# A change to a kernel

A Trainium2 kernel in raw Bass. Each change is traced through the code before it is run; then its result is given, and at the end why.

## The inputs

From the reference program:

~~~python
D_MODEL = 1024
BATCH = 1
SEQ = 512
DEPTH = 2
DEC_BATCH = 8
DEC_SEQ = 1
PAST_LEN = 2048
PAGE_SIZE = 128
MIX_HALF = D_MODEL // 2
SC_WIDTH = MIX_HALF
SC_K = 3
GLA_HEADS = 4
GLA_DV = MIX_HALF // GLA_HEADS
GLA_DK = GLA_DV // 2
GLA_RANK = 16
GLA_TAU = 16.0
GLA_CHUNK = 16
FOX_HEADS = 8
FOX_HD = MIX_HALF // FOX_HEADS
Q_BLOCK = 128
FOX_BIAS_LO = 3.0
FOX_BIAS_HI = 12.0
CF_WIDTH = MIX_HALF
CF_K = 31
D_FF = ((8 * D_MODEL + 3 * 256 - 1) // (3 * 256)) * 256
DN_ALPHA = (2 * DEPTH) ** 0.25
DN_BETA = (8 * DEPTH) ** -0.25
EPS = 1e-5
AB_SPLITS = (SC_WIDTH, SC_WIDTH, SC_WIDTH, GLA_HEADS * GLA_DK, GLA_HEADS * GLA_DK, GLA_HEADS * GLA_DV, GLA_HEADS * GLA_DV, GLA_RANK)
CD_SPLITS = (FOX_HEADS * FOX_HD, FOX_HEADS * FOX_HD, FOX_HEADS * FOX_HD, FOX_HEADS, CF_WIDTH, CF_WIDTH)
F32 = jnp.float32
kernel_name = 'hybrid_conv_gla_fox_conformer_step'
~~~

The reference program's inputs, by name, type and shape:

~~~text
x_prompt: float32 [1, 512, 1024]
x_sample: float32 [8, 1, 1024]
state_conv_a: float32 [8, 2, 512]
state_gla: float32 [8, 4, 64, 128]
cache_k: float32 [160, 128, 8, 64]
cache_v: float32 [160, 128, 8, 64]
cache_logf: float32 [160, 128, 8]
state_conv_d: float32 [8, 30, 512]
page_table: int32 [8, 16]
ab_w_in: float32 [1024, 3088]
ab_conv_w: float32 [3, 512]
gla_w_gate2: float32 [16, 256]
gla_b_gate: float32 [256]
gla_norm_g: float32 [128]
ab_w_out: float32 [1024, 1024]
cd_w_in: float32 [1024, 2568]
fox_b_f: float32 [8]
cf_conv_w: float32 [31, 512]
cf_conv_b: float32 [512]
cf_ln_g: float32 [512]
cf_ln_b: float32 [512]
cd_w_out: float32 [1024, 1024]
ffn_w_in: float32 [2, 1024, 5632]
ffn_w_out: float32 [2, 2816, 1024]
ln_g: float32 [2, 2, 1024]
ln_b: float32 [2, 2, 1024]
~~~

## The kernel

This version passes the check below. Parts that the changes do not touch are left out, as marked.

~~~python
from contextlib import ExitStack
import numpy as np
import concourse.bass as bass
from concourse import mybir
F32 = mybir.dt.float32
F32R = mybir.dt.float32r
BF16 = mybir.dt.bfloat16
I32 = mybir.dt.int32
ALU = mybir.AluOpType
ACT = mybir.ActivationFunctionType
AX = mybir.AxisListType.X
P = 128
D = 1024
KD = D // P
# ... lines 15 to 17 left out
HT = T // 2
# ... lines 19 to 24 left out
HALF_KF = KF // 2
# ... lines 26 to 31 stand in the diff
CLAMPED = "VectorE clamps the table to the cache's pages, and the sync engine waits for that"
# ... lines 33 to 42 left out
CD_GROUPS = (CD_Q, CD_GATE, CD_K, CD_GATE, CD_V)
# ... lines 44 to 59 stand in the diff
for _name, _w in _PARAMS:
    PARAM_AT[_name] = _n
    _n += _w
PARAM_COLS = _n
CONST_AT = {"ident": 0, "ones": 128, "later": 256, "scan": 384, "pick": 896, "causal": 904, "rows": 1032, "batch": 1040}
CONST_COLS = 904 + 128 + 8 + 4
IMASK_COLS = LEVELS * 64 + 128
def bass_hybrid_step(nc, A, O):
    with ExitStack() as ctx:
# ... lines 69 to 71 left out
        def sem(name):
            return ctx.enter_context(nc.semaphore(name))
# ... lines 74 to 92 left out
        par = keep("par", [P, PARAM_COLS])
        con = keep("con", [P, CONST_COLS])
        mean = at("mean", [P, T], small[0])
        imask = keep("imask", [P, IMASK_COLS], I32)
        table = keep("table", [1, NB * PAGES], I32)
        ident_b = keep("ident_b", [P, P], BF16)
        causal_b = keep("causal_b", [P, P], BF16)
        o_rstd = small[0]
        rstd = keep("rstd", [P, T])
# ... lines 102 to 111 left out
        tiny = keep("tiny", [P, 16])
# ... lines 113 to 120 left out
        ident = con[:, 0:128]
        ones = con[:, 128:256]
# ... lines 123 to 191 left out
        prob = at("prob", [P, 2, 2, 512], o_xs + 8192)
# ... lines 193 to 197 left out
        ps = ctx.enter_context(nc.psum_tensor("ps", [P, 8, 512], F32))
# ... lines 199 to 214 left out
        ln_part = sem("ln_part")
        ln_added = sem("ln_added")
        ln_middle = sem("ln_middle")
        ln_squared = sem("ln_squared")
# ... lines 219 to 222 left out
        ln_veps = sem("ln_veps")
# ... lines 224 to 229 stand in the diff
        cd_scaled, cd_done = sem("cd_scaled"), sem("cd_done")
# ... lines 231 to 256 left out
        s_ready, neg_max, exp_done, p_ready, p_turned, pt_copied, pv_done, o_evac = (
            sem(n) for n in ("s_ready", "neg_max", "exp_done", "p_ready", "p_turned", "pt_copied", "pv_done", "o_evac"))
# ... lines 259 to 267 left out
        m_part, m_rows, r_ready, past_copied, l_copied = (
            sem(n) for n in ("m_part", "m_rows", "r_ready", "past_copied", "l_copied"))
# ... lines 270 to 272 left out
        PH = {}
# ... lines 274 to 280 left out
        def halves(ap):
            return ap.rearrange("p (h n) -> p h n", h=2)
        @block.sync
        def _(sp):
# ... lines 285 to 333 left out
            def page_slots(first, behind):
                for u in range(first, behind):
# ... lines 336 to 338 left out
                    sp.wait_ge(pages_free, u + 1)
                    for g in range(4):
                        sp.dma_start(pages[:, u % 4, g, :], cache[bass.ds(of_batch[0][4 * (u % 4) + g], 1)].rearrange("o p n -> p (o n)"))\
# ... lines 342 to 348 stand in the diff
            beside = 4 * NB + 4 + sum(VALUES_BEHIND.values())
            page_slots(issued, beside)
            sp.wait_ge(slot_used, SPLIT + PH["cd_in"][0] + TILES_CD)
            sp.dma_start(conv_state[:], A["conv_d_state"]).then_inc(state_in, 16)
# ... lines 353 to 356 left out
            with sp.Fori(0, 11) as i:
                weights("f1_in", i)
# ... lines 359 to 365 stand in the diff
            sp.wait_ge(logf_sent, 16)
            sp.wait_ge(conv_sent, 16)
        @block.scalar
        def _(act):
# ... lines 370 to 422 left out
                m, at = (4 * i + j + 1) * tiles // slots - 1, PARAM_AT["ln_gb"] + 16 * LN_OF[idx]
# ... lines 424 to 470 left out
            def scaled_row(idx, k):
                at = PARAM_AT["ln_gb"] + 16 * LN_OF[idx] + 2 * k
                act.wait_ge(ln_scaled, LN_BASE[idx] + k + 1)
                nc.scalar.activation(x[:, k, :], x[:, k, :], ACT.Identity, bias=par[:, at + 1:at + 2],
                                     scale=par[:, at:at + 1]).then_inc(ln_out, 1)
# ... lines 476 to 486 left out
                product(name, lambda i, j: after_tile(2 * i + j // 2) if j % 2 == 1 else None, peeled=2)
# ... lines 488 to 497 stand in the diff
                    t = gate_0 if first else gate_t
                    at = 2 if first else 0
                    act.wait_ge(gate_scaled, m0 + m + 1)
                    nc.scalar.activation(t[:], t[:], ACT.Silu, bias=wgb[:, at, 1:2]).then_inc(gate_ready, 1)
                def hidden(m, first=False):
# ... lines 503 to 642 left out
            def forget_logits(h):
                act.wait_ge(f_sum, 2 * h + 2)
                nc.scalar.activation(frow[0][:, HT * h:HT * h + HT], ps[:, 4, 0:HT], ACT.Identity,
                                     bias=par_of("b_f", 1)).then_inc(f_read, 1)
# ... lines 647 to 649 left out
            def forget_gates():
                act.wait_ge(f_read, 4)
                link(nc.scalar.activation(frow[1][:], frow[0][:], ACT.Abs))
                link(nc.scalar.activation(frow[1][:], frow[1][:], ACT.Exp, scale=-1.0))
                link(nc.scalar.activation(frow[2][:], frow[1][:], ACT.Ln, bias=1.0))
                nc.scalar.activation(frow[3][:], frow[2][:], ACT.Exp, scale=-1.0).then_inc(f_log, 1)
            def shifted(i, j, done, func=ACT.Identity):
                act.wait_ge(cd_scaled, done + 1)
                dst = pj2[:, CD_GROUPS[i] + j, :]
                nc.scalar.activation(dst, dst, func, bias=wgb[:, 4 * i + j, 1:2]).then_inc(cd_done, 1)
            def gate_shifted(t):
                act.wait_ge(cd_scaled, 4 + 4 * (t // 2) + t + 1)
                dst = pj2[:, CD_GATE + t, :]
                nc.scalar.activation(dst, dst, ACT.Sigmoid, bias=wgb[:, GATE_TILES[t], 1:2]).then_inc(cd_done, 1)
            def score_rows_of(part):
                act.wait_ge(pages_free, 16 * part + 20)
                act.wait_ge(kt_done, part)
                nc.scalar.activation(score_rows[:], ps[:, 5 + 2 * part, :], ACT.Copy).then_inc(ks_copied, 1)
            def cached_exps(part):
                act.wait_ge(s_shifted, part + 1)
# ... lines 670 to 689 stand in the diff
                if i == 0:
# ... lines 691 to 694 left out
                    else:
# ... lines 696 to 702 stand in the diff
                elif i == 2:
# ... lines 704 to 712 stand in the diff
                    scaled_row(1, 2 * j + 1)
# ... lines 714 to 720 left out
            def value_tokens(c):
                act.wait_ge(v_turned, c + 2)
                nc.scalar.activation(vtok2[:, c, :], ps[:, (2, 3, 4, 2)[c], :], ACT.Copy).then_inc(v_tok, 1)
# ... lines 724 to 738 left out
            def conv_out():
                g, b = par_of("cf_g", 4), par_of("cf_lb", 4)
                for k in range(4):
                    act.wait_ge(cv_scaled, k + 1)
                    nc.scalar.activation(pj2[:, CD_GATE + k, :], pj2[:, CD_GATE + k, :], ACT.Silu,
                                         bias=b[:, k:k + 1], scale=g[:, k:k + 1]).then_inc(cv_out, 1)
# ... lines 745 to 747 left out
            def evacuate(pair):
                act.wait_ge(pv_done, 4 * pair + 4)
                nc.scalar.activation(pj2[:, CD_Q + pair, 0:TP], ps[:, 4, :], ACT.Copy).then_inc(o_evac, 1)
            for n in range(STEPS):
# ... lines 752 to 754 left out
# ... lines 755 to 761 stand in the diff
# ... lines 762 to 781 left out
        def _(pool):
# ... lines 783 to 914 left out
# ... lines 915 to 920 stand in the diff
            pe.sem_inc(pages_free, 4)
            def idle_products(count):
                for _ in range(count):
                    nc.tensor.matmul(ps[:, 7, 0:264], q_wide[:, 0, 0:P], q_wide[:].rearrange("p a n -> p (a n)")[:, 0:264], start=True, stop=True)
            pe.wait_ge(dve_own, 1)
            idle_products(5)
# ... lines 927 to 939 left out
            def product(name, split=None, idx=None, ln=None, rows=x_rows, order=range(KD), behind_tile=None, behind_body=None,
                        behind_slot=None, inside=None, within=None):
                s, slots, t, _ = PH[name]
                hi, lo = rows
                end = T if ln is None else TX
                def body(i, first_slots=False, behind=None, within=None):
                    for j in range(4):
# ... lines 947 to 955 left out
                        if name in BLOCKS:
                            par2, tile, first, lastk = j // 2, t // 2 + i, j % 2 == 0, j % 2 == 1
# ... lines 958 to 1020 left out
            def product_halves(name, split, rows, first, behind=None):
                s, _, t, _ = PH[name]
                hi, lo = rows
                for half in range(2):
                    for j in range(4):
                        pe.wait_ge(w_rest, s + 4 * half + j + 1)
                        for t2 in range(2):
# ... lines 1028 to 1030 left out
                            for k in range(4):
                                if j == 0 and t2 == 0:
                                    pe.wait_ge(x_split, split + 4 * half + k + 1)
                                mm = three(out, j % 2, 4 * (first ^ half) + k, 4 * t2 + k, hi, lo, k == 0, k == 3)
                            mm.then_inc(slot_used if t2 else half_done, 1)
                            if half == 0 and behind:
                                behind(2 * j + t2)
            def mean_sums(idx):
# ... lines 1039 to 1047 stand in the diff
                for r in range(2):
                    for h in range(2):
                        mm = nc.tensor.matmul(ps[:, 4 + h, 0:HT], ones, sq[:, r, HT * h:HT * h + HT], start=r == 0, stop=r == 1)
                mm.then_inc(ln_var, 1)
            def sums(idx):
                j, base = LN_OF[idx], LN_BASE[idx]
                pe.wait_ge(ln_part, j + 1)
# ... lines 1055 to 1258 left out
            def turn_scores(part):
                pe.wait_ge(ks_copied, part + 1)
                pe.wait_ge(s_ready_all, part)
                for s in range(4):
                    mm = nc.tensor.transpose(ps[:, 6, P * s:P * s + P], score_rows[:, P * s:P * s + P], ident)
                mm.then_inc(kt_done, 1)
            def scores(n):
                pair, tt = n // 4, UNIT_TILES[n % 4]
                w = P * (tt + 1)
                if n == 0:
                    pe.wait_ge(acc_free[0], PH["cd_in"][2] // 2 + 10 + 1)
# ... lines 1270 to 1276 stand in the diff
                                     pj2[r0:r0 + 64, CD_K + pair, 0:w], start=True, stop=False)
                for h2 in range(2):
                    r0 = 64 * h2 + 32 * (pair % 2)
# ... lines 1280 to 1294 stand in the diff
                for u in range(first, first + VALUES_BEHIND.get(m, 0)):
                    value_slot(u)
                if (i, j) == (1, 1):
                    pe.wait_ge(later_in, 1)
                    pe.wait_ge(ln_centered, LN_BASE[1] + KD)
                    for h in range(2):
# ... lines 1301 to 1303 left out
                        mm = nc.tensor.matmul(out, ones, lf_later[:, 8 * h:8 * h + 8, :].rearrange("p g n -> p (g n)"),
                                              start=False, stop=True)
                    mm.then_inc(later_sum, 1)
                if i == 2 and j % 2 == 0:
# ... lines 1308 to 1327 stand in the diff
                    pe.wait_ge(q_staged, b + 1)
                first, last = b % 4 == 0, b % 4 == 3
                pe.wait_ge(page_in[s], 64 * b + 64)
                for pair in range(4):
                    for g in range(4):
                        mm = nc.tensor.matmul(ps[32 * g:32 * g + 32, 5 + 2 * (b // 4), P * s:P * s + P],
                                              q_wide[:, b % 2, 32 * pair:32 * pair + 32], pages[:, s, g, P * pair:P * pair + P],
                                              start=first and s == 0 and pair == 0, stop=last and s == 3 and pair == 3)
                mm.then_inc(pages_free, 1)
# ... lines 1337 to 1343 left out
            def maxima_cast(part, bank):
                pe.wait_ge(m_diag, part + 1)
                nc.tensor.matmul(ps[:, bank, 256:288], ones[0:32, :], small_b[0:32, 0:32], start=True, stop=True).then_inc(m_cast, 1)
# ... lines 1347 to 1351 left out
            def values_turned(c):
# ... lines 1353 to 1359 left out
                for h in range(4):
# ... lines 1361 to 1372 stand in the diff
            def outputs(n):
                pair, tt = n // 4, UNIT_TILES[n % 4]
# ... lines 1375 to 1417 left out
            used = sum(VALUES_BEHIND.values())
            value_slot(used)
            for c in range(3):
                values_turned(c)
# ... lines 1422 to 1434 stand in the diff
                    value_slot(used)
# ... lines 1436 to 1453 left out
            def deviations_cast():
                pe.wait_ge(root_ready, 3)
                pe.wait_ge(acc_free[1], PH["f1_out"][2] // 2 + 3 + 2)
                for c, t, behind in ((0, 0, P), (1, P, 2 * P), (2, 2 * P, HT), (2, HT, 3 * P), (3, 3 * P, TP), (4, TP, T)):
                    row = t - min(P * c, T - P)
# ... lines 1459 to 1467 stand in the diff
            own = [0]
# ... lines 1469 to 1473 left out
            for free in (acc_free[0], acc_free[1], hid_ready):
                dve.sem_inc(free, 1)
# ... lines 1476 to 1485 left out
            def residual_and_center(name, idx):
                s, slots, t, tiles = PH[name]
                base = LN_BASE[idx]
                done = 0
                for m in range(tiles):
# ... lines 1491 to 1503 left out
                    if m >= 4:
                        first = done
# ... lines 1506 to 1510 left out
                        if m < 7:
                            dve.wait_ge(ln_centered, base + done)
                            if m == 4:
                                link(V.tensor_tensor(rstd[:], x[:, CENTERED[0], :], x[:, CENTERED[1], :], ALU.add))
                                first = 2
                            for i in range(first, done):
                                last = V.tensor_tensor(rstd[:], rstd[:], x[:, CENTERED[i], :], ALU.add)
# ... lines 1518 to 1521 left out
            def residual(name, idx):
# ... lines 1523 to 1525 left out
                for m in range(tiles):
                    dve.wait_ge(slot_used, SPLIT + s + (m + 1) * slots // tiles)
                    V.scalar_tensor_tensor(out=halves(x[:, m, :]), in0=halves(x[:, m, :]), scalar=ALPHA, in1=acc(m),
                                           op0=ALU.mult, op1=ALU.add).then_inc(acc_free[m % 2], 1)
# ... lines 1530 to 1537 stand in the diff
                                        xh[:, :, T:TX].bitcast(F32), ALU.subtract).then_inc(gb_split, 1)
# ... lines 1539 to 1544 stand in the diff
                if m % 2:
# ... lines 1546 to 1552 left out
            def second_halves(name, idx):
                s, _, t, _ = PH[name]
                at = PARAM_AT["ln_gb"] + 16 * LN_OF[idx]
                hi = {0: 2, 1: 3, 3: 5}[idx] * KD
                for m in range(KD):
                    of_half(name, 1, m)
                    dve.wait_ge(acc_free[m % 2], (t + KD + m) // 2 + 1)
                    V.tensor_tensor(halves(x[:, m, :]), halves(x[:, m, :]), acc(m), ALU.add).then_inc(acc_free[m % 2], 1)
# ... lines 1561 to 1568 stand in the diff
                                        xh[:, :, T:TX].bitcast(F32), ALU.subtract).then_inc(gb_split, 1)
# ... lines 1570 to 1575 stand in the diff
            def center(idx, ks):
                for k in ks:
                    V.scalar_tensor_tensor(out=halves(x[:, k, :]), in0=ps[:, 6:8, 0:HT], scalar=-1.0 / D,
                                           in1=halves(x[:, k, :]), op0=ALU.mult, op1=ALU.add).then_inc(ln_centered, 1)
            def add_squares(idx):
                dve.wait_ge(ln_sq, LN_BASE[idx] + KD)
                link(V.tensor_tensor(sq[:, 0:4, :], sq[:, 0:4, :], sq[:, 4:8, :], ALU.add))
                V.tensor_tensor(sq[:, 0:2, :], sq[:, 0:2, :], sq[:, 2:4, :], ALU.add).then_inc(ln_sq_added, 1)
            def inverse_deviation(idx):
                dve.wait_ge(ln_std, LN_OF[idx] + 1)
# ... lines 1586 to 1588 left out
            def mean_taken(dst, j, at, copied, count):
                V.tensor_copy(wgb[:, at, :], ps[:, 2 * j + 1, HT:HT + 2]).then_inc(wgb_ready, 1)
                dve.wait_ge(wgb_ready, copied)
                V.scalar_tensor_tensor(out=halves(dst), in0=halves(mean[:]), scalar=wgb[:, at, 0:1], in1=acc(j),
                                       op0=ALU.mult, op1=ALU.subtract).then_inc(acc_free[j], 1)
                dve.wait_ge(acc_free[j], count)
            def scaled(dst):
                return V.scalar_tensor_tensor(out=dst, in0=dst, scalar=-1.0, in1=rstd[:], op0=ALU.mult, op1=ALU.mult)
            def normalise_last(idx):
                base = LN_BASE[idx]
                dve.wait_ge(ln_squared, 1)
# ... lines 1600 to 1618 stand in the diff
                    dve.wait_ge(x_hi, lo + k + 1)
                    V.tensor_tensor(xl[:, k, 0:T], src(k), xh[:, k, 0:T].bitcast(F32), ALU.subtract).then_inc(x_split, 1)
            def x_rows(k):
                return x[:, k, :]
            def hidden(name, idx):
                s, _, t, _ = PH[name]
# ... lines 1625 to 1770 left out
            def sample_keys(part):
                dve.wait_ge(vb_sum, part + 1)
                for b in range(4 * part, 4 * part + 4):
                    for h2 in range(2):
                        r = slice(64 * h2, 64 * h2 + 64)
                        last = V.tensor_tensor(gla_kv[r, b], ps[r, 4 + b % 4, 0:256].rearrange("p (a v) -> p a v", a=2),
# ... lines 1777 to 1838 left out
            def chunk_state(c):
# ... lines 1840 to 1842 left out
                for hp in range(2):
                    for h2 in range(2):
# ... lines 1845 to 1848 left out
                        else:
                            last = V.scalar_tensor_tensor(out=gla_s[r, c, hp, :], in0=gla_s[r, c - 1, hp, :],
# ... lines 1851 to 1905 left out
            def taken(m):
                dve.wait_ge(slot_used, m + (SPLIT + PH["cd_in"][0] + 1))
                V.tensor_copy(wgb[:, m, :], ps[:, 2 * (m % 2) + 1, HT:HT + 2]).then_inc(wgb_ready, 1)
                dve.wait_ge(wgb_ready, m + (44 + 1))
                if m < 4:
                    V.tensor_scalar(wgb[:, m, 1:2], wgb[:, m, 1:2], 64 ** -0.5, None, ALU.mult)
                V.scalar_tensor_tensor(out=halves(tile_of(m)), in0=halves(mean[:]), scalar=wgb[:, m, 0:1], in1=acc(m),
                                       op0=ALU.mult, op1=ALU.subtract).then_inc(acc_free[m % 2], 1)
            def of_rows(m):
                dst = tile_of(m)
                dve.wait_ge(acc_free[m % 2], m // 2 + (CD0 + 2))
                ins = V.scalar_tensor_tensor(out=dst, in0=dst, scalar=-(64 ** -0.5) if m < 4 else -1.0, in1=rstd[:],
                                             op0=ALU.mult, op1=ALU.mult)
                if m // 4 in (1, 3) and m % 2:
                    link(ins)
                else:
                    ins.then_inc(cd_scaled, 1)
# ... lines 1923 to 1933 left out
            for g in range(PAGES - 3, -1, -1):
# ... lines 1935 to 1944 stand in the diff
                last = V.tensor_copy(qblk[r, :, :, h2], pj2[r, CD_Q:CD_Q + 4, TP:T])
            link(last)
            def stage_query(b):
# ... lines 1948 to 1952 left out
                at_ = 8 * (b % 4)
                V.tensor_copy(wide[:, :, at_:at_ + 2], qblk[:, :, b:b + 1, :].rearrange("p a o c -> p a (o c)")).then_inc(q_staged, 1)
# ... lines 1955 to 1957 left out
            def forget_gates(part):
# ... lines 1959 to 2009 left out
            def taps(count, tiles):
                for _ in range(count):
                    left = [t for t in range(tiles) if tapped[t] < CF_TAPS]
                    if not left:
                        return
                    t = min(left, key=lambda t: (tap_of[t], t))
                    j = tapped[t]
                    out = pj2[:, CD_GATE + t, 0:TP]
                    if j == 0:
                        ins = V.tensor_scalar(out, upad[:, t, 0:TP], wd[:, t, 0:1], par_of("cf_b", 4)[:, t:t + 1], ALU.mult, ALU.add)
                    else:
                        dve.wait_ge(d_tap, tap_of[t])
                        ins = V.scalar_tensor_tensor(out=out, in0=upad[:, t, j:j + TP], scalar=wd[:, t, j:j + 1], in1=out,
                                                     op0=ALU.mult, op1=ALU.add)
                    ins.then_inc(d_tap, 1)
                    taps_issued[0] += 1
                    tapped[t], tap_of[t] = j + 1, taps_issued[0]
# ... lines 2027 to 2030 left out
            def maxima_diagonal(part, bank):
                dve.wait_ge(m_rows, part + 1)
                link(V.tensor_reduce(small_c[0:32, 0:1], ps[0:32, bank, P:2 * P], AX, ALU.max))
                V.tensor_scalar(small_b[0:32, 0:32], ident[0:32, 0:32], small_c[0:32, 0:1], None, ALU.mult).then_inc(m_diag, 1)
            def shift(part, bank):
                dve.wait_ge(m_cast, part + 1)
                rows = sa[:, 32 * part:32 * part + 32]
                V.tensor_tensor(rows, rows, ps[:, bank, 256:288][:, :, None].to_broadcast([P, 32, PAGES + 1]), ALU.subtract)\
                    .then_inc(s_shifted, 1)
            def stage_p(b):
                if b >= 2:
                    dve.wait_ge(pages_free, 4 * b + 32)
                    past_at = 8 * ((b - 2) % 4)
                    V.memset(p_blocks[:, b % 2, :, past_at:past_at + 8], 0.0)
                at_ = 8 * (b % 4)
                V.tensor_copy(p_blocks[:, b % 2, :, at_:at_ + 8],
                              s_all[:, b:b + 1, :, 0:PAGES].rearrange("p o h g -> p g (o h)")).then_inc(p_staged, 1)
            def weight_rest(m):
# ... lines 2049 to 2051 left out
                dve.wait_ge(w_rounded, n + 1)
# ... lines 2053 to 2064 stand in the diff
                    of_rows(4 * i + j)
# ... lines 2066 to 2073 left out
                    if (i, j) == (1, 1):
                        dve.wait_ge(later_sum, 1)
                        V.tensor_copy(decay[:].rearrange("p b h g -> p g (b h)"),
                                      ps[:, 6:8, :].rearrange("p k (g n) -> p (k g) n", g=8)).then_inc(decay_ready, 1)
# ... lines 2078 to 2114 stand in the diff
                    dve.wait_ge(pv_all, part)
# ... lines 2116 to 2131 left out
            def conv_center(h):
                dve.wait_ge(cv_mean, h + 1)
                for k in range(4):
                    row = pj2[:, CD_GATE + k, cols(h)]
                    last = V.scalar_tensor_tensor(out=row, in0=ps[:, 6 - h, 0:HT], scalar=-1.0 / 512, in1=row, op0=ALU.mult, op1=ALU.add)
# ... lines 2137 to 2140 left out
            def sample_outputs():
# ... lines 2142 to 2144 left out
                for h2 in range(2):
# ... lines 2146 to 2150 left out
                    link(V.tensor_tensor(acc_o, of(self_p[r, :]), pj2[r, CD_V:CD_V + 4, TP:T], ALU.mult))
# ... lines 2152 to 2165 stand in the diff
                if n == 9:
# ... lines 2167 to 2169 left out
                if n in STAGED_IN:
                    if STAGED_IN[n] == 4:
                        dve.wait_ge(p_all, 2)
                    stage_p(STAGED_IN[n])
                if n == 13:
# ... lines 2175 to 2184 stand in the diff
            dve.wait_ge(o_evac, 4)
            for k in range(4):
                dve.wait_ge(x_hi, 4 * KD + 1 + k)
                V.tensor_tensor(fox_lo[:, k, :], pj2[:, CD_Q + k, :], fox_hi[:, k, :].bitcast(F32), ALU.subtract).then_inc(x_split, 1)
# ... lines 2189 to 2208 left out
LN_BASE = [0, 8, None, 16, 24]
LN_OF = [0, 1, None, 2, 3]
# ... lines 2211 to 2283 left out
    par = np.zeros((P, PARAM_COLS), np.float32)
# ... lines 2285 to 2336 left out
~~~

## The check

Each version is built for the chip and then run in the instruction-level simulator with its race detector on. The run must end, and the outputs must be finite and agree with the reference within bounds. A version can fail by a data race, a semaphore race, a deadlock, NaN or inf, wrong values, a read of memory that it has not written, or a refusal by the build. The simulator fills memory that was never written with NaN and refuses most reads of bytes that still belong to an earlier tile. The race detector takes semaphore waits and drains, with what follows from them, as order. Queue order serves between TensorE's matmuls and transposes, except in the row-tile case below; on another engine it does not order a compute instruction's write after an earlier compute instruction's read, whatever the distance. It also counts as data races, when nothing orders them, two engines on one PSUM bank and 32-partition quadrant, reads included; two matmuls from different row tiles of one tiling mode into one bank and quadrant; and two Pool instructions in which different Q7 cores both read or both write the same 16 partitions, the cores being counted from each operand's start partition. A wait on an engine's compute instruction covers its earlier compute instructions. Most reads of SBUF or PSUM bytes last written under another tensor's name are refused, padding included.

## Change 1, to the kernel above

~~~diff
--- before.py
+++ after.py
@@ -26,6 +26,8 @@
 ALPHA = float(4 ** 0.25)
 EPS = 1e-5
 GUESS = 3
+POOL_CENTERED = (5, 6, 7)
+POOL_OUT = (2, 5)
 CENTERED = (3, 4, 0, 5, 1, 6, 2, 7)
 CENTERED_AT = {4: (0, 1, 2), 5: (3, 4), 6: (5, 6), 7: (7,)}
 NEG = -1e30
@@ -44,16 +46,17 @@
 GATE_TILES = (4, 6, 12, 14)
 TILES_GATED = {1: (0, 1, 1, 2), 2: (2, 2, 2, 2), 3: (2, 3, 3, 4), 4: (4, 4, 4, 4)}
 STEPS = 16
-TAPS_BESIDE = {(1, 2): 5, (1, 3): 3, (2, 0): 7, (2, 1): 7, (2, 2): 7, (2, 3): 7, (3, 0): 3, (3, 1): 1, (3, 2): 1, (3, 3): 3, (4, 0): 6, (4, 1): 7, (4, 2): 4, (4, 3): 3}
+TAPS_BESIDE = {(1, 2): 5, (1, 3): 3, (2, 0): 7, (2, 1): 7, (2, 2): 7, (2, 3): 7, (3, 0): 3, (3, 1): 2, (3, 2): 4, (3, 3): 4, (4, 0): 1, (4, 1): 7, (4, 2): 4, (4, 3): 3}
 STEP_TAPS = (5, 5, 5, 4, 5, 5, 4, 5, 4, 5, 4, 5, 4, 0, 0, 0)
 CONV_AT = 13
 UNIT_TILES = (3, 0, 2, 1)
-KEYS_BEHIND = {5: 4, 6: 2, 7: 3, 8: 2, 9: 3, 10: 2, 11: 3, 12: 2, 13: 3, 14: 2, 15: 3, 16: 3}
-VALUES_BEHIND = {17: 2, 18: 3, 19: 3}
+KEYS_WITHIN = 4
+KEYS_BEHIND = {5: 1, 6: 3, 7: 3, 8: 2, 9: 3, 10: 3, 11: 2, 12: 3, 13: 3, 14: 2, 15: 3}
+VALUES_BEHIND = {16: 3, 17: 3, 18: 2, 19: 3}
 VALUES_AHEAD = 2
-STEP_VALUES = (1, 2, 1, 3, 1, 2, 1, 3, 1, 2, 1, 3, 1, 0, 0, 0)
-QUERY_BESIDE = {6: 2, 8: 3, 10: 4, 11: 5, 13: 6, 14: 7}
-STAGED_IN = {0: 3, 2: 4, 4: 5, 6: 6, 8: 7}
+STEP_VALUES = (1, 1, 1, 3, 1, 1, 1, 3, 1, 1, 1, 3, 1, 0, 0, 0)
+QUERY_BESIDE = {6: 2, 7: 3, 9: 4, 10: 5, 12: 6, 13: 7}
+STAGED_IN = {2: 4, 4: 5, 6: 6, 8: 7}
 _PARAMS = [("ln_gb", 64), ("conv_a", 12), ("conv_d", 124), ("cf_b", 4), ("cf_g", 4), ("cf_lb", 4),
            ("b_gate", 2), ("norm_g", 1), ("b_f", 1), ("w_r", 256), ("w_gate2", 256)]
 PARAM_AT, _n = {}, 0
@@ -224,6 +227,7 @@
         ln_std = sem("ln_std")
         ln_scaled = sem("ln_scaled")
         ln_out = sem("ln_out")
+        ln_pool = sem("ln_pool")
         ln_sq_added = sem("ln_sq_added")
         gb_hi, gb_split = sem("gb_hi"), sem("gb_split")
         gate_scaled, up_scaled, wgb_ready = sem("gate_scaled"), sem("up_scaled"), sem("wgb_ready")
@@ -342,7 +346,7 @@
                           .then_inc(page_in[u % 4], 16)
             of_batch, issued = [None], 0
             for m in range(TILES_CD - 8 + SPLIT):
-                count = 2 if m < 4 else KEYS_BEHIND[m + 2]
+                count = 3 if m == 3 else 2 if m < 4 else KEYS_BEHIND[m + 2]
                 page_slots(issued, issued + count)
                 issued += count
                 weight_slot("cd_in" if m < TILES_CD - 8 else "cd_out", 2 + m // 4 if m < TILES_CD - 8 else 0, m % 4)
@@ -359,7 +363,10 @@
             with sp.Fori(0, 4) as i:
                 weights("f1_out", i)
             for first, behind in ((0, 2), (2, 4), (4, 6), (6, 7), (7, 8)):
-                sp.wait_ge(ln_out, 3 * KD + behind)
+                by_pool = sum(k < behind for k in POOL_OUT)
+                sp.wait_ge(ln_out, 3 * KD + behind - by_pool)
+                if by_pool:
+                    sp.wait_ge(ln_pool, len(POOL_CENTERED) + by_pool)
                 sp.dma_start(O["y"][:, first:behind, :], x[:, first:behind, :]).then_inc(y_sent, 16)
             sp.wait_ge(y_sent, 80)
             sp.wait_ge(out_sent, 16 * OUT_CD)
@@ -488,10 +495,12 @@
             def normalise_last(idx):
                 act.wait_ge(ln_sum, LN_OF[idx] + 1)
                 nc.scalar.activation(halves(rstd[:]), ps[:, 6:8, 0:HT], ACT.Square).then_inc(ln_squared, 1)
+                nc.scalar.activation(halves(mean[:]), ps[:, 6:8, 0:HT], ACT.Copy, scale=1.0 / D).then_inc(ln_squared, 1)
                 act.wait_ge(token_sum, 3)
                 nc.scalar.activation(small_c[:, 0:5], ps[:, 4, 0:5], ACT.Sqrt, bias=eps_c[:, 0:1], scale=1.0 / D).then_inc(ln_std, 1)
                 for k in range(KD):
-                    scaled_row(idx, k)
+                    if k not in POOL_OUT:
+                        scaled_row(idx, k)
             def gated(name, idx):
                 m0 = 0 if name == "f0_in" else 22
                 def gate(m, first=False):
@@ -670,20 +679,18 @@
                 nc.scalar.activation(s_all[:, 4 * part:4 * part + 4], s_all[:, 4 * part:4 * part + 4], ACT.Exp).then_inc(p_all, 1)
             def exps(n):
                 w, b = P * (UNIT_TILES[n % 4] + 1), n % 2
-                act.wait_ge(neg_max, n + 1)
                 if n >= 2:
                     act.wait_ge(p_turned, n - 1)
                 for h2 in range(2):
-                    last = nc.scalar.activation(prob[:, b, h2, 0:w], ps[:, h2, 0:w], ACT.Exp, bias=tiny[:, 2 * b + h2:2 * b + h2 + 1],
-                                                accum_out=tiny[:, 4 + 2 * b + h2:5 + 2 * b + h2])
-                last.then_inc(exp_done, 1)
+                    act.wait_ge(neg_max, 2 * n + h2 + 1)
+                    nc.scalar.activation(prob[:, b, h2, 0:w], ps[:, h2, 0:w], ACT.Exp, bias=tiny[:, 2 * b + h2:2 * b + h2 + 1],
+                                         accum_out=tiny[:, 4 + 2 * b + h2:5 + 2 * b + h2]).then_inc(exp_done, 1)
             def probabilities(n):
                 w, b = P * (UNIT_TILES[n % 4] + 1), n % 2
-                act.wait_ge(r_ready, n + 1)
                 for h2 in range(2):
-                    last = nc.scalar.activation(prob[:, b, h2, 0:w], prob[:, b, h2, 0:w], ACT.Copy,
-                                                scale=tiny[:, 8 + 2 * b + h2:9 + 2 * b + h2])
-                last.then_inc(p_ready, 1)
+                    act.wait_ge(r_ready, 2 * n + h2 + 1)
+                    nc.scalar.activation(prob[:, b, h2, 0:w], prob[:, b, h2, 0:w], ACT.Copy,
+                                         scale=tiny[:, 8 + 2 * b + h2:9 + 2 * b + h2]).then_inc(p_ready, 1)
             def at_slot(i, j):
                 if (i, j) == (4, 3):
                     exps(0)
@@ -696,7 +703,7 @@
                         for t in range(4):
                             shifted(0, t, t)
                     return
-                if (i, j) == (4, 1):
+                if (i, j) == (4, 0):
                     score_rows_of(1)
                 if i in (1, 3) and j % 2 == 0:
                     gate_shifted(i - 1 + j // 2)
@@ -704,9 +711,9 @@
                     shifted(2, j, 6 + j)
                 elif i == 4:
                     shifted(4, j, 12 + j)
-                if (i, j) == (2, 3):
+                if (i, j) == (2, 2):
                     score_rows_of(0)
-                if (i, j) == (4, 0):
+                if (i, j) == (3, 3):
                     cached_exps(0)
                 if i == 1:
                     scaled_row(1, 2 * j)
@@ -755,7 +762,7 @@
                 if n < STEPS - 1:
                     exps(n + 1)
                     probabilities(n + 1)
-                if n == 1:
+                if n == 0:
                     cached_exps(1)
                 if n in (CONV_AT + 1, CONV_AT + 2):
                     conv_squares(n - CONV_AT - 1)
@@ -915,6 +922,14 @@
             pool.wait_ge(out_sent, 16 * OUT_CD)
             product("f1_in", hidden("f1_in"))
             squares_added("f1_out", 4)
+            pool.wait_ge(ln_squared, 2)
+            for k in POOL_CENTERED:
+                nc.gpsimd.tensor_tensor(x[:, k, :], x[:, k, :], mean[:], ALU.subtract).then_inc(ln_pool, 1)
+            for k in POOL_OUT:
+                at_ = PARAM_AT["ln_gb"] + 16 * LN_OF[4] + 2 * k
+                pool.wait_ge(ln_scaled, LN_BASE[4] + k + 1)
+                nc.gpsimd.tensor_scalar(x[:, k, :], x[:, k, :], par[:, at_:at_ + 1], par[:, at_ + 1:at_ + 2], ALU.mult, ALU.add)\
+                    .then_inc(ln_pool, 1)
         @block.tensor
         def _(pe):
             pe.sem_inc(slot_used, SPLIT)
@@ -1039,9 +1054,7 @@
                 j = LN_OF[idx]
                 pe.wait_ge(ln_part, j + 1)
                 for h in range(2):
-                    nc.tensor.matmul(ps[:, 6 + h, 0:HT], ones, rstd[:, HT * h:HT * h + HT], start=True, stop=False)
-                for h in range(2):
-                    mm = nc.tensor.matmul(ps[:, 6 + h, 0:HT], ones, x[:, KD - 1, HT * h:HT * h + HT], start=False, stop=True)
+                    mm = nc.tensor.matmul(ps[:, 6 + h, 0:HT], ones, rstd[:, HT * h:HT * h + HT], start=True, stop=True)
                 mm.then_inc(ln_sum, 1)
             def square_sums(idx):
                 pe.wait_ge(ln_sq_added, LN_OF[idx] + 1)
@@ -1270,7 +1283,7 @@
                     pe.wait_ge(rows_ready, 1)
                     pe.wait_ge(cd_done, 12)
                 else:
-                    pe.wait_ge(exp_done, n)
+                    pe.wait_ge(exp_done, 2 * n)
                 for h2 in range(2):
                     r0 = 64 * h2
                     nc.tensor.matmul(ps[:, h2, 0:w], pj2[r0:r0 + 64, CD_Q + pair, P * tt:P * tt + P],
@@ -1280,15 +1293,12 @@
                     nc.tensor.matmul(ps[:, h2, 0:w], left_rows[r0:r0 + 32, P * tt:P * tt + P],
                                      right_rows[pair // 2][r0:r0 + 32, 0:w], start=False, stop=False)
                 for h2 in range(2):
-                    mm = nc.tensor.matmul(ps[:, h2, P * tt:w], ident_b[:], causal_b[:], start=False, stop=True)
-                mm.then_inc(s_ready, 1)
+                    nc.tensor.matmul(ps[:, h2, P * tt:w], ident_b[:], causal_b[:], start=False, stop=True).then_inc(s_ready, 1)
             def key_slots(i, j):
                 m = 4 * i + j
-                if m == 5:
-                    pe.wait_ge(ln_std, 2)
-                elif m == 15:
+                if m == 14:
                     self_scores()
-                first = sum(KEYS_BEHIND.get(t, 0) for t in range(m))
+                first = KEYS_WITHIN + sum(KEYS_BEHIND.get(t, 0) for t in range(m))
                 for u in range(first, first + KEYS_BEHIND.get(m, 0)):
                     key_slot(u)
                 first = sum(VALUES_BEHIND.get(t, 0) for t in range(m))
@@ -1308,20 +1318,25 @@
                     forget_logits(j // 2)
                 elif i == 2:
                     forget_parts_added(j // 2)
-                if m == 16:
+                if m == 15:
                     maxima_cast(0, 4)
+                elif m == 17:
+                    turn_scores(1)
                 elif m == 18:
-                    turn_scores(1)
                     scores(0)
                 elif m == 19:
                     maxima_turned(1, 6)
             def within_tile(i, j):
-                if (i, j) == (4, 0):
+                if (i, j) == (1, 1):
+                    pe.wait_ge(ln_std, 2)
+                    for u in range(KEYS_WITHIN):
+                        key_slot(u)
+                elif (i, j) == (3, 3):
                     maxima_turned(0, 4)
             def key_slot(u):
                 b, s = u // 4, u % 4
                 if s == 0:
-                    if b == 1:
+                    if b == 4:
                         pe.wait_ge(decay_ready, 1)
                     elif b == 5:
                         turn_scores(0)
@@ -1361,12 +1376,12 @@
                     mm = nc.tensor.transpose(ps[:, (2, 3, 4, 2)[c], P * h:P * h + P], pj2[:, CD_V + h, P * c:P * c + P], ident)
                 mm.then_inc(v_turned, 1)
             def turned(n):
-                pe.wait_ge(p_ready, n + 1)
                 if n == 0:
                     pe.wait_ge(v_tok, 5)
                 else:
                     pe.wait_ge(pt_copied, n)
                 for h2 in range(2):
+                    pe.wait_ge(p_ready, 2 * n + h2 + 1)
                     for c in range(UNIT_TILES[n % 4] + 1):
                         mm = nc.tensor.transpose(ps[:, 2 + h2, P * c:P * c + P], prob[:, n % 2, h2, P * c:P * c + P], ident)
                 mm.then_inc(p_turned, 1)
@@ -1422,13 +1437,12 @@
             for u in range(used + 1, used + VALUES_AHEAD):
                 value_slot(u)
             values_turned(3)
+            maxima_cast(1, 6)
             used += VALUES_AHEAD
             for n in range(STEPS):
                 if n < STEPS - 1:
                     scores(n + 1)
-                if n == 0:
-                    maxima_cast(1, 6)
-                elif n == 5:
+                if n == 5:
                     cached_sums()
                 turned(n)
                 for _ in range(STEP_VALUES[n]):
@@ -1459,9 +1473,14 @@
                     mm = nc.tensor.matmul(ps[:, 2 + t // HT, t % HT:t % HT + behind - t], small_c[:, 8 + c:9 + c].to_broadcast([P, P]),
                                           ident[:, row:row + behind - t], start=True, stop=True)
                 mm.then_inc(root_cast, 1)
+            def idle_products(count):
+                for _ in range(count):
+                    nc.tensor.matmul(ps[:, 5, 0:P], ones, ident, start=True, stop=True)
             product("f1_out", idx=4)
             sums(4)
+            idle_products(4)
             deviations_by_token()
+            idle_products(2)
             deviations_cast()
         @block.vector
         def _(dve):
@@ -1530,8 +1549,6 @@
                     if 0 < m < KD - 1:
                         dve.wait_ge(acc_free[m % 2], (t + m) // 2 + 2)
                         link(V.tensor_tensor(rstd[:], x[:, 0, :] if m == 1 else rstd[:], x[:, m, :], ALU.add))
-                        if m == KD - 2:
-                            dve.sem_inc(ln_part, 1)
                     if m == 0:
                         dve.wait_ge(gb_hi, LN_OF[idx] + 1)
                         V.tensor_tensor(xl[:, :, T:TX], par[:, at:at + 16].rearrange("p (k c) -> p k c", c=2),
@@ -1539,6 +1556,7 @@
                     dve.wait_ge(x_hi, hi + m + 1)
                     V.scalar_tensor_tensor(out=xl[:, m, 0:T], in0=x[:, m, :], scalar=par[:, at + 2 * m:at + 2 * m + 1],
                                            in1=xh[:, m, 0:T].bitcast(F32), op0=ALU.mult, op1=ALU.subtract).then_inc(x_split, 1)
+                V.tensor_tensor(rstd[:], rstd[:], x[:, KD - 1, :], ALU.add).then_inc(ln_part, 1)
             def of_half(name, half, m):
                 s, _, t, _ = PH[name]
                 n = KD * half + m
@@ -1561,8 +1579,6 @@
                     if 0 < m < KD - 1:
                         dve.wait_ge(acc_free[m % 2], (t + KD + m) // 2 + 2)
                         link(V.tensor_tensor(rstd[:], x[:, 0, :] if m == 1 else rstd[:], x[:, m, :], ALU.add))
-                        if m == KD - 2:
-                            dve.sem_inc(ln_part, 1)
                     if m == 0:
                         dve.wait_ge(gb_hi, LN_OF[idx] + 1)
                         V.tensor_tensor(xl[:, :, T:TX], par[:, at:at + 16].rearrange("p (k c) -> p k c", c=2),
@@ -1570,6 +1586,7 @@
                     dve.wait_ge(x_hi, hi + m + 1)
                     V.scalar_tensor_tensor(out=xl[:, m, 0:T], in0=x[:, m, :], scalar=par[:, at + 2 * m:at + 2 * m + 1],
                                            in1=xh[:, m, 0:T].bitcast(F32), op0=ALU.mult, op1=ALU.subtract).then_inc(x_split, 1)
+                V.tensor_tensor(rstd[:], rstd[:], x[:, KD - 1, :], ALU.add).then_inc(ln_part, 1)
             def mean_of_rows(idx):
                 dve.wait_ge(ln_sum, LN_OF[idx] + 1)
                 link(V.tensor_scalar(halves(mean[:]), ps[:, 6:8, 0:HT], 1.0 / D, None, ALU.mult))
@@ -1600,19 +1617,23 @@
                 def center(k):
                     return V.scalar_tensor_tensor(out=halves(x[:, k, :]), in0=ps[:, 6:8, 0:HT], scalar=-1.0 / D,
                                                   in1=halves(x[:, k, :]), op0=ALU.mult, op1=ALU.add).then_inc(ln_middle, 1)
-                center(0)
                 dve.wait_ge(ln_var, LN_OF[idx] + 1)
                 V.scalar_tensor_tensor(out=halves(rstd[:]), in0=halves(rstd[:]), scalar=-1.0 / D, in1=ps[:, 0:2, 0:HT],
                                        op0=ALU.mult, op1=ALU.add).then_inc(ln_veps, 1)
-                for k in range(1, 5):
+                dve.wait_ge(ln_squared, 2)
+                center(0)
+                for k in range(1, 3):
                     center(k)
                 dve.wait_ge(ln_std, LN_OF[idx] + 1)
                 V.reciprocal(small_c[:, 8:13], small_c[:, 0:5]).then_inc(root_ready, 1)
-                for k in range(5, KD):
+                for k in range(3, KD - len(POOL_CENTERED)):
                     center(k)
                 dve.wait_ge(root_cast, 5)
                 for k in range(KD):
-                    dve.wait_ge(ln_middle, k + 1)
+                    if k in POOL_CENTERED:
+                        dve.wait_ge(ln_pool, k - POOL_CENTERED[0] + 1)
+                    else:
+                        dve.wait_ge(ln_middle, k + 1)
                     V.tensor_tensor(halves(x[:, k, :]), halves(x[:, k, :]), ps[:, 2:4, 0:HT], ALU.mult).then_inc(ln_scaled, 1)
             def rest_rows(src, lo):
                 for k in range(KD):
@@ -1935,10 +1956,9 @@
                 link(V.tensor_tensor(lf_later[:, g, :], lf_later[:, g + 1, :], lfp[:, g + 1, :], ALU.add))
             dve.sem_inc(later_in, 1)
             inverse_deviation(1)
-            for m in range(3):
+            taken(3)
+            for m in range(4):
                 of_rows(m)
-            taken(3)
-            of_rows(3)
             dve.wait_ge(cd_done, 4)
             for h2 in range(2):
                 r = slice(64 * h2, 64 * h2 + 64)
@@ -2053,12 +2073,14 @@
                 V.tensor_tensor(wl[:, slot % SPLIT, 0:KD * P], raw[:, slot, 0:KD * P], wh[:, slot % SPLIT, 0:KD * P].bitcast(F32),
                                 ALU.subtract).then_inc(w_rest, 1)
             def unit_max(n):
-                dve.wait_ge(s_ready, n + 1)
-                V.tensor_reduce(tiny[:, n % 2 * 2:n % 2 * 2 + 2], ps[:, 0:2, 0:P * (UNIT_TILES[n % 4] + 1)], AX, ALU.max, negate=True).then_inc(neg_max, 1)
-            def inverse_sum(n):
-                b = n % 2 * 2
-                dve.wait_ge(exp_done, n + 1)
-                V.reciprocal(tiny[:, 8 + b:10 + b], tiny[:, 4 + b:6 + b]).then_inc(r_ready, 1)
+                for h2 in range(2):
+                    at_ = 2 * (n % 2) + h2
+                    dve.wait_ge(s_ready, 2 * n + h2 + 1)
+                    V.tensor_reduce(tiny[:, at_:at_ + 1], ps[:, h2, 0:P * (UNIT_TILES[n % 4] + 1)], AX, ALU.max, negate=True).then_inc(neg_max, 1)
+            def inverse_sum(n, h2):
+                at_ = 2 * (n % 2) + h2
+                dve.wait_ge(exp_done, 2 * n + h2 + 1)
+                V.reciprocal(tiny[:, 8 + at_:9 + at_], tiny[:, 4 + at_:5 + at_]).then_inc(r_ready, 1)
             for i in range(1, 5):
                 for j in range(4):
                     taken(4 * i + j)
@@ -2078,37 +2100,41 @@
                         dve.wait_ge(decay_ready, 1)
                         V.memset(s_all[:, :, :, PAGES], NEG)
                         link(V.memset(p_blocks[:], 0.0))
-                    if (i, j) == (3, 2):
+                    if (i, j) == (3, 0):
                         add_decay(0)
                     if 4 * i + j in QUERY_BESIDE:
                         stage_query(QUERY_BESIDE[4 * i + j])
-                    if i == 3 and j < 3:
+                    if i == 3 and j < 2:
                         forget_gates(j)
-                    if (i, j) == (3, 3):
+                    elif (i, j) == (4, 0):
+                        forget_gates(2)
+                    if (i, j) == (3, 2):
                         dve.wait_ge(self_sum, 1)
                         link(V.tensor_copy(s_all[0:1, :, :, PAGES].rearrange("p b (a c) -> p b a c", a=4),
                                            ps[0:1, 4, 0:64].rearrange("p (a b c) -> p b a c", a=4, b=NB)))
                         maxima(0)
-                    elif (i, j) == (4, 0):
+                    elif (i, j) == (3, 3):
                         shift(0, 4)
-                        taps(TAPS_BESIDE[4, 0] // 2, 4)
+                        taps(TAPS_BESIDE[3, 3] // 2, 4)
                         dve.wait_ge(p_all, 1)
                         for b in range(2):
                             stage_p(b)
-                    done = TAPS_BESIDE[4, 0] // 2 if (i, j) == (4, 0) else 0
+                    done = TAPS_BESIDE[3, 3] // 2 if (i, j) == (3, 3) else 0
                     taps(TAPS_BESIDE.get((i, j), 0) - done, TILES_GATED[i][j])
-                    if (i, j) == (3, 3):
+                    if (i, j) == (3, 2):
                         maxima_diagonal(0, 4)
                     if (i, j) == (3, 0):
                         dve.wait_ge(cd_done, 10)
                         V.tensor_tensor(small_a[:].rearrange("p (a b c) -> p a b c", a=4, b=NB), qblk[:],
                                         pj2[:, CD_K:CD_K + 4, TP:T][:, :, :, None].to_broadcast([P, 4, NB, 2]), ALU.mult).then_inc(self_in, 1)
                     if (i, j) == (4, 2):
+                        stage_p(2)
                         unit_max(0)
-                    elif (i, j) == (4, 3):
-                        stage_p(2)
                         add_decay(1)
                         maxima(1)
+                    elif (i, j) == (4, 3):
+                        maxima_diagonal(1, 6)
+                        stage_p(3)
             def mask_values(part):
                 dve.wait_ge(pages_free, 52 + 16 * part)
                 if part > 0:
@@ -2152,14 +2178,13 @@
                     link(V.tensor_tensor(acc_o, acc_o, cached, ALU.add))
                     last = V.tensor_tensor(pj2[r, CD_Q:CD_Q + 4, TP:T], acc_o, of(small_d[r, :]), ALU.mult)
                 last.then_inc(y_cd, 1)
-            inverse_sum(0)
-            maxima_diagonal(1, 6)
+            for h2 in range(2):
+                inverse_sum(0, h2)
+            shift(1, 6)
             for n in range(STEPS):
                 if n < STEPS - 1:
                     unit_max(n + 1)
-                if n == 0:
-                    shift(1, 6)
-                elif n == 4:
+                if n == 4:
                     cached_parts()
                 elif n == 6:
                     cached_inverse()
@@ -2175,10 +2200,11 @@
                     mask_values(1)
                 elif n == 14:
                     sample_outputs()
-                taps(min(3, STEP_TAPS[n]), 4)
-                if n < STEPS - 1:
-                    inverse_sum(n + 1)
-                taps(max(0, STEP_TAPS[n] - 3), 4)
+                for h2 in range(2):
+                    taps(min(1, STEP_TAPS[n]), 4)
+                    if n < STEPS - 1:
+                        inverse_sum(n + 1, h2)
+                taps(max(0, STEP_TAPS[n] - 2), 4)
                 if n in (CONV_AT + 1, CONV_AT + 2):
                     conv_center(n - CONV_AT - 1)
             assert tapped == [CF_TAPS] * 4
~~~

### Trace

1. The diff, in order.
- Constants: POOL_CENTERED and POOL_OUT are new. TAPS_BESIDE, KEYS_*, VALUES_BEHIND, STEP_VALUES, QUERY_BESIDE and STAGED_IN are rescheduled.
- Semaphore `ln_pool` is added.
- Sync: page count is 3 at m=3; the y store waits on `ln_out` and `ln_pool`.
- ScalarE: last LN writes `mean` and skips rows 2 and 5. `exps`/`probabilities` signal per half. `score_rows_of` and `cached_exps` move one slot earlier.
- Pool: centres rows 5–7, scales rows 2 and 5.
- TensorE: `mean_sums` loses the x[7] product. `s_ready` is per half. Key slots go within tile 5. The maxima, turn and cast steps move. Idle products go to bank 5.
- VectorE: x[7] is added to rstd before `ln_part`. The last LN is reordered, `taken(3)` precedes `of_rows`, and per-half max/reciprocal and the step order change.

2. Totals. KEYS: 4 + (1+3+3+2+3+3+2+3+3+2+3) = 32 = 4·NB. VALUES: 11 behind, 2 ahead, STEP_VALUES 19, giving 32. TAPS_BESIDE sums to 64 and STEP_TAPS to 60, giving 124 = 4·31, so `assert tapped == [CF_TAPS] * 4` holds. In a step of 4 the taps are 1+1+2.

3. Does `KEYS_BEHIND[m + 2]` hit the removed key 16? `three(out, j % 2, ...)` beside `wl[:, slot % SPLIT` indicates SPLIT=2. The loop then runs m=0..13, and the last key is 15, which exists.

4. Page ring. Cumulative issues by m: 2,4,6,9,12,15,17,20,23,25,28,31,33,36. `pages_free` starts at 4, so weight 8+m needs issued−4 slots consumed: 5 at m=3, 8 at m=4, 32 at m=13. TensorE has consumed 5 after tile 5, 8 after 6, 11, 13, 16, 19, 21, 24, 27, 29, and 32 after tile 15. Weight 8+m thus needs at most tile m+3, so no cycle. Then `beside` = 32+4+11 = 47; page 46 needs 43 consumed, which is exactly the state after tile 19.

5. Queries. b=2 staged beside tile 6, used at u=8 in tile 7; b=3 at 7, used in 8; b=4 at 9, used in 10; b=5 at 10, used in 11; b=6 at 12, used in 13; b=7 at 13, used in 14. Each is staged before its use. Two buffers: b=7 needs slots 0..23 consumed, and 24 are after tile 12. The exact wait in `stage_query` is left out.

6. Moved `decay_ready`, from b==1 to b==4. Do keys of b<4 touch banks 6–7, which VectorE reads for `decay`? They write `ps[..., 5 + 2 * (b // 4), ...]`, bank 5 only; bank 7 begins at b=4, and bank 6 at `turn_scores(0)` for b=5. The earlier key slots still open with `pe.wait_ge(ln_std, 2)`, which guards banks 4–5 of the variance sums.

7. Cached score chain, part 0. ScalarE (2,2) waits `pages_free` 20, met after tile 9. u=20 falls in tile 11, then `add_decay(0)` runs at VectorE tile 12. `self_scores` in tile 14 needs `self_in` from tiles 12 and 13; VectorE tile 14 takes `self_sum`, `maxima(0)` and the diagonal, whose rows come within tile 15. The cast is after tile 15, with shift and exps at tile 15. Every stage moved by one tile together, so the relative order is kept.

8. Part 1. `score_rows_of(1)` at (4,0) needs 32 keys, met after tile 15. `turn_scores(1)` is at 17; `add_decay(1)` and `maxima(1)` at VectorE 18; the rows at 19; the diagonal at (4,3); the cast before the step loop; then `shift(1, 6)`. Could shift block TensorE? `inverse_sum(0)` precedes it on VectorE, so `probabilities(0)` can run. The waits in `values_turned` are left out.

9. Value staging. b=0,1 at tile 15; b=2 at 18 waits 40, meaning value slots 0–3, done in tile 17; b=3 at 19 waits 44, slots 0–7, done in tile 18. u=8 in tile 19 has b=2; u=12 has b=3. Then b=4 at n=2 needs 12 slots and has `p_all` 2 from ScalarE's n=0. b=5 at n=4 needs 16, present after step 2. b=6 at n=6 needs 20, after step 4. b=7 at n=8 needs 24; step 7 brings 25. Uses at steps 3, 5, 7 and 11 all follow staging.

10. Per-half attention. `s_ready` 2n+h2+1 feeds the reduction of bank h2; TensorE then writes only the other bank. ScalarE reads bank 0 after `neg_max` 2n+1 while VectorE reads bank 1. `scores(n)` waits `exp_done` 2n, both halves of the previous unit. Overwriting `prob` and the sum and reciprocal columns of `tiny` at n is held by `p_turned` n−1, which follows `p_ready` and `r_ready` of n−2; overwriting its maximum columns is held by the wait of `scores(n)` on `exp_done` 2n. Reciprocal columns 8+at_ match the scale read.

11. `rstd` plus x[7]. Is x[7], just written on VectorE, read with no wait? At m=7 the loop passes `dve.wait_ge(x_hi, hi + m + 1)`; the rounding that raises `x_hi` must read the finished x[7]. The m=6 add is `link`ed. `ln_part` now rides on the add itself, once per LN.

12. Last LN. ScalarE writes rstd, then mean; `ln_squared` reaches 2. VectorE touches rstd and banks 0–1 meanwhile, and banks 6–7 only after `dve.wait_ge(ln_squared, 2)`, so no two-engine access there. `mean` was last read by VectorE before `ln_part`, which `ln_sum` follows; it is written under its own name before Pool reads it.

13. Pool: all operands are SBUF fp32 from partition 0, so the cores keep their own partitions. VectorE scales rows 5,6,7 after `ln_pool` 1,2,3; rows 0–4 use `ln_middle` 1..5, with five `center` calls. Pool's output waits are 24+k+1 on `ln_scaled`. The store: behind=4 waits `ln_out` 27 and `ln_pool` 4; behind=6 waits 28 and 5; then 29 and 30. ScalarE gives exactly six.

14. `idle_products` is redefined after the first call has run, so the early call keeps bank 7. The later one writes bank 5, while `normalise_last` uses banks 0–4 and 6–7.

15. `forget_gates(2)` moved from (3,2) to (4,0), past the bank 4 and small_* uses. Its body is left out, so aliasing there cannot be read; `rows_ready` is still needed only in tile 18. The split taps at (3,3) use four tiles; TILES_GATED gives four there, though the gating lines are left out.

16. Counts and waits agree on every printed path. The riskiest printed new access is Pool centring x against ScalarE's `mean`, closed by `pool.wait_ge(ln_squared, 2)`; the residual risk is the unseen `forget_gates` body. A pass is forecast.

Verdict before the run: it passes the check (chance of passing: 77 in 100).

### Result

The version passed the check. It also gave the right result on a Trainium2 chip.

## Why change 1 passed

A near version deadlocked:

~~~text
DeadlockException: Deadlock detected!
simulate(): machine quiescent with 12 timeline(s) still parked — deadlock:
  Core 0: PE waits for DVE, DVE waits for PE.
  The program has branches, so an instruction said to be still to come may never run.
  Core 0: PE is stuck at I-7385 (EventSemaphore, just before kernel.py:1351): decay_ready (Sem204) is 0 and must be >= 1. DVE I-11411 (TensorCopy, kernel.py:2099) would add 1, but DVE is stuck at it.
  Core 0: DVE is stuck at I-11411 (TensorCopy, kernel.py:2099): later_sum (Sem203) is 0 and must be >= 1. PE I-7407 (Matmult, kernel.py:1317) would add 1, but comes 21 instructions after I-7385, where PE is stuck.
[cut]
~~~

From that version to this one (the hunks that bear on the fault; 8 others are left out):

~~~diff
--- before.py
+++ after.py
@@ -1340,5 +1337,5 @@
                 b, s = u // 4, u % 4
                 if s == 0:
-                    if b == 1:
+                    if b == 4:
                         pe.wait_ge(decay_ready, 1)
                     elif b == 5:
~~~

The place most easily broken is the order between TensorE's wait on `decay_ready` and its own product that raises `later_sum`. With `KEYS_WITHIN = 4`, slots 0–3 run inside tile 5, so `KEYS_BEHIND[5] = 1` makes slot 4 (b=1, s=0) run behind tile 5. In `key_slots` that loop stands before the `(1, 1)` block with `.then_inc(later_sum, 1)`.

The near version still had `if b == 1:`, so TensorE parked at I-7385 on `decay_ready`. VectorE's copy I-11411, which would raise it, waited on `later_sum`, due from I-7407, 21 instructions after I-7385. The message names this cycle, and no other hunk of that diff bears on it.

With `if b == 4:` the wait falls at slot 16, in tile 10, after the product of tile 5. The wait is still early enough: slots with b below 4 write bank 5 (`5 + 2 * (b // 4)`), while the copy reads banks 6–7. In the printed code, after the `later_sum` product bank 7 is next written by keys at b=4, and bank 6 by `turn_scores(0)` at b=5.

In the kernel before the change `KEYS_BEHIND[5]` was 4, so slot 4 came in tile 6 and b=1 was safe. The deciding rule, that an engine must not wait for what its own later instruction enables, is shown by the code and the message.

The trace in hindsight. The forecast was right, but its reasons close the real risk only in part. Step 6 comes nearest: it rightly finds that keys of b<4 leave banks 6–7 alone. It never sets slot 4, now behind tile 5, before the `later_sum` product, which is why the wait had to move. Step 16 names Pool centring as the riskiest access instead.

Step 7 is false in "Every stage moved by one tile together": `add_decay(0)` moved two tiles, from (3, 2) to (3, 0), and the `self_in` product stayed at (3, 0). Its conclusion "the relative order is kept" is false for these two as well: on VectorE `add_decay(0)` now comes before the `self_in` product, which it followed before. The recounted totals hold.

Steps 5, 8 and 15 touch left-out lines (`stage_query`, `values_turned`, `forget_gates`); the pass settles these for the simulator, and the chip run gave the right result.

To carry over. When slots of a software-pipelined loop move earlier, recount which slot meets each wait, and check that the same engine has already issued the instruction on which that wait's producer depends; then check that a postponed wait still precedes the first write to the banks it guards.
